# A change to a kernel

A Trainium2 kernel in Tile. Each change is traced through the code before it is run; then its result is given, and at the end why.

## The inputs

From the reference program:

~~~python
D_MODEL = 1024
BATCH = 1
SEQ = 256
DEPTH = 1
DEC_BATCH = 8
DEC_SEQ = 1
PAST_LEN = 1024
PAGE_SIZE = 128
MIX_WIDTH = D_MODEL
H_RET = 8
D_RET = MIX_WIDTH // (2 * H_RET)
H_ATT = 8
D_HEAD = MIX_WIDTH // (2 * H_ATT)
RET_W = H_RET * D_RET
ATT_W = H_ATT * D_HEAD
H_IDX = 8
D_IDX = 64
TOPK_MAX = 256
N_EXPERTS = 32
TOP_K = 4
D_FF = D_MODEL
SWIGLU_LIMIT = 7.0
SWIGLU_ALPHA = 1.702
ROPE_THETA = 10000.0
EPS = 1e-6
CHUNK = 128
Q_BLOCK = 128
IN_COLS = 4 * RET_W + 3 * ATT_W + H_IDX * D_IDX + D_IDX + H_IDX
kernel_name = 'hymba_retention_dsa_moe_adaln_step'
F32 = jnp.float32
_drawn_inputs = setup_inputs
def setup_inputs(seed: int = 0) -> dict:
    key = jax.random.key(seed)
    ks = jax.random.split(key, 32)
    n_pages = PAST_LEN // PAGE_SIZE
    n_used = DEC_BATCH * n_pages
    n_pool = n_used + n_used // 4
    def nrm(k, shape, scale):
        return jax.random.normal(k, shape, F32) * scale
    page_table = jax.random.permutation(ks[0], n_pool)[:n_used].reshape(DEC_BATCH, n_pages).astype(jnp.int32)
    return {
        'x_prompt': nrm(ks[1], (BATCH, SEQ, D_MODEL), 1.0),
        'x_sample': nrm(ks[2], (DEC_BATCH, DEC_SEQ, D_MODEL), 1.0),
        'cache_k': nrm(ks[3], (DEPTH, n_pool, PAGE_SIZE, H_ATT, D_HEAD), 1.0),
        'cache_v': nrm(ks[4], (DEPTH, n_pool, PAGE_SIZE, H_ATT, D_HEAD), 1.0),
        'cache_idx_k': nrm(ks[5], (DEPTH, n_pool, PAGE_SIZE, D_IDX), 1.0),
        'state_ret': nrm(ks[6], (DEPTH, DEC_BATCH, H_RET, D_RET, D_RET), 1.0),
        'page_table': page_table,
        'c_prompt': nrm(ks[7], (BATCH, D_MODEL), 1.0),
        'c_sample': nrm(ks[8], (DEC_BATCH, D_MODEL), 1.0),
        'ada_w': nrm(ks[9], (DEPTH, D_MODEL, 6 * D_MODEL), 0.5 * D_MODEL ** -0.5),
        'ada_b': nrm(ks[10], (DEPTH, 6 * D_MODEL), 0.02),
        'norm1_w': 1.0 + nrm(ks[11], (DEPTH, D_MODEL), 0.02),
        'w_in': nrm(ks[12], (DEPTH, D_MODEL, IN_COLS), D_MODEL ** -0.5),
        'q_norm_w': 1.0 + nrm(ks[13], (DEPTH, D_HEAD), 0.02),
        'k_norm_w': 1.0 + nrm(ks[14], (DEPTH, D_HEAD), 0.02),
        'idx_k_norm_w': 1.0 + nrm(ks[15], (DEPTH, D_IDX), 0.02),
        'ret_gn_w': 1.0 + nrm(ks[16], (DEPTH, RET_W), 0.02),
        'w_out': nrm(ks[17], (DEPTH, MIX_WIDTH, D_MODEL), MIX_WIDTH ** -0.5),
        'norm2_w': 1.0 + nrm(ks[18], (DEPTH, D_MODEL), 0.02),
        'router_w': nrm(ks[19], (DEPTH, D_MODEL, N_EXPERTS), D_MODEL ** -0.5),
        'router_b': nrm(ks[20], (DEPTH, N_EXPERTS), 0.01),
        'w_gate_up': nrm(ks[21], (DEPTH, N_EXPERTS, D_MODEL, 2 * D_FF), D_MODEL ** -0.5),
        'b_gate_up': nrm(ks[22], (DEPTH, N_EXPERTS, 2 * D_FF), 0.01),
        'w_down': nrm(ks[23], (DEPTH, N_EXPERTS, D_FF, D_MODEL), D_FF ** -0.5),
        'b_down': nrm(ks[24], (DEPTH, N_EXPERTS, D_MODEL), 0.01),
    }
def setup_inputs(seed=0):
    import zlib
    import numpy as np
    out = dict(_drawn_inputs(seed))
    spreads = {}
    factors = {'cache_k': 3.323,
     'cache_idx_k': 2.851,
     'q_norm_w': 8.0,
     'k_norm_w': 8.236,
     'idx_k_norm_w': 2.908,
     'ret_gn_w': 7.647,
     'router_b': 9.304,
     'b_gate_up': 28.694,
     'b_down': 35.625,
     'norm2_w': 3.842}
    for name, (base, spread) in spreads.items():
        noise = np.random.default_rng([zlib.crc32(name.encode()), seed]).standard_normal(out[name].shape)
        drawn = base * np.exp(spread * noise) if base else spread * noise
        out[name] = __import__('jax').numpy.asarray(drawn.astype(out[name].dtype))
    for name, factor in factors.items():
        out[name] = (out[name] * factor).astype(out[name].dtype)
    return out
~~~

## The kernel

This version passes the check below. Parts that the changes do not touch are left out, as marked.

~~~python
import math
from contextlib import ExitStack
import numpy as np
import concourse.bass as bass
import concourse.tile as tile
from concourse import mybir
from concourse._compat import with_exitstack
F32 = mybir.dt.float32
BF16 = mybir.dt.bfloat16
I32 = mybir.dt.int32
AF = mybir.ActivationFunctionType
ALU = mybir.AluOpType
AX = mybir.AxisListType
PSUM = bass.MemoryType.PSUM
D = 1024
NPAGE, PAGE = 8, 128
PAST = NPAGE * PAGE
KTOP_P, KTOP_S = 64, 256
NE, CAP = 32, 64
EPS = 1e-6
BIG = 1.0e30
PADV = -3.0e38
RING, RING2 = 5, 8
SPILL_AT = 15
def _consts():
# ... lines 26 to 29 left out
    def rot(pos):
        inv = np.power(f(10000.0), -np.arange(0, 64, 2, dtype=f) / f(64)).astype(f)
        a = pos.astype(f)[:, None] * inv[None, :]
        a = np.concatenate([a, a], -1)
        s = np.sin(a)
        s[:, :32] *= -1
        return np.cos(a).astype(f), s.astype(f)
    cp, sp = rot(np.arange(256))
    cs, ss = rot(np.full(128, PAST))
    c["cos"] = np.concatenate([cp[:128], cp[128:], cs], 1)
    c["sin"] = np.concatenate([sp[:128], sp[128:], ss], 1)
    lg = np.log1p(-np.power(f(2.0), -5.0 - np.arange(8, dtype=f))).astype(f)
    i = np.arange(128, dtype=f)
    rel = i[None, :] - i[:, None]
    dec = np.where(rel[:, None, :] >= 0, np.exp(np.maximum(rel, 0)[:, None, :] * lg[None, :, None]), 0).reshape(128, 1024)
    c["qdec"] = np.exp((i + 1)[:, None] * lg[None, :])
    c["kdec"] = np.exp((127 - i)[:, None] * lg[None, :])
# ... lines 47 to 58 left out
    c["kg8"] = (p % 8)[:, None]
    c["pidx"] = p[:, None]
    c["ones"] = np.ones((128, 128))
    c["hm"] = (t32[:, None] == np.arange(8)[None, :]) * 1.0
    c["bg"] = (np.arange(8)[None, None, :] == 4 * np.arange(2)[None, :, None] + g[:, None, None]).reshape(128, 16)
    c["pnm"] = ((np.arange(128) % 32)[None, None, :] == 4 * np.arange(2)[None, :, None] + g[:, None, None]).reshape(128, 256)
    c["bhm"] = ((t32 // 2)[:, None] == np.arange(8)[None, :]) & (t32[:, None] < 16)
    sr = np.zeros((128, 4, 2, 32))
    for pp in range(128):
        if t32[pp] < 16:
            sr[pp, g[pp], t32[pp] % 2, t32[pp] // 2] = 1
    c["srow"] = sr.reshape(128, 256)
    pers = {}
    pers["ident"] = np.eye(128)
# ... lines 73 to 75 left out
    pers["iota2"] = np.tile(io, 2)[None, :].repeat(128, 0)
    pers["iota256"] = np.arange(256)[None, :].repeat(128, 0)
    pers["rowp"] = (t32 == 0)[:, None].repeat(128, 1)
    pers["rows"] = ((t32 - 1)[:, None] == np.arange(32)[None, :]) & (t32[:, None] >= 1)
    pers["csel"] = np.zeros((128, 4, 32))
# ... lines 81 to 86 left out
    def pack(d):
        off, o, parts = {}, 0, []
        for k, v in d.items():
            v = np.asarray(v, f).reshape(128, -1)
            off[k] = (o, v.shape[1])
            o += v.shape[1]
            parts.append(v)
        return np.ascontiguousarray(np.concatenate(parts, 1)), off
    return pack(pers), pack(c), np.ascontiguousarray(dec, f)
@with_exitstack
def hybrid_step(ctx, tc, A, O, KP, KT, DEC, poff, toff, dbg=None, stop=None):
    nc = tc.nc
    dbg = dbg or {}
    V, S, G, T = nc.vector, nc.scalar, nc.gpsimd, nc.tensor
    def pool(name, bufs=1, space=None):
        kw = {} if space is None else {"space": space}
        return tc.tile_pool(name=name, bufs=bufs, **kw)
# ... lines 104 to 107 left out
    def wtile(src, shape):
        w = rings[wq[0] % len(rings)].tile([128, 2048], F32, name="w")
        n = int(np.prod(shape[1:]))
        v = w[:, :n]
        if len(shape) == 3:
            v = v.rearrange("p (a b) -> p a b", a=shape[1])
        nc.sync.dma_start(v, src)
        wq[0] += 1
        return v
    kp = per.tile([128, KP.shape[1]], F32, name="kp")
    S.dma_start(kp, KP)
    def P(n, rows=128):
        o, w = poff[n]
        return kp[:rows, o:o + w]
    ident = P("ident")
    x = per.tile([128, 3, D], F32, name="x")
    ada = per.tile([128, 3, 512], F32, name="ada")
    mixT = per.tile([128, 8, 288], F32, name="mixT")
    ones_b = per.tile([128, 128], BF16, name="ones_b")
    tri_b = per.tile([128, 128], BF16, name="tri_b")
    psx = ExitStack()
    ps = psx.enter_context(pool("ps", 1, PSUM))
    pre = ExitStack()
    prep = pre.enter_context(pool("pre"))
    b8 = pre.enter_context(pool("b8", 2))
    b4 = pre.enter_context(pool("b4", 4))
    b2 = pre.enter_context(pool("b2", 6))
    b1 = pre.enter_context(pool("b1", 8))
    kgp = pre.enter_context(pool("kgp", 6))
    def acc(name="acc"):
        return ps.tile([128, 512], F32, name="acc", bufs=4)
    def trp():
        return ps.tile([128, 512], F32, name="tr", bufs=3)
    def smp():
        return ps.tile([128, 512], F32, name="sm", bufs=1)
    kt_ = prep.tile([128, KT.shape[1]], F32, name="kt")
    S.dma_start(kt_, KT)
    def C(n, rows=128):
        o, w = toff[n]
        return kt_[:rows, o:o + w]
    def transpose(out, in_):
        k = in_.shape[0]
        T.transpose(out, in_, ident[:k, :k])
    cr = b4.tile([32, D], F32, name="t4")
# ... lines 152 to 154 left out
    adb = b8.tile([128, 2048], F32, name="t8")[:, :1536].rearrange("p (a b) -> p a b", a=3)
    G.memset(adb, 0.0)
    adn = b4.tile([128, D], F32, name="t4").rearrange("p (a b) -> p a b", a=2)
    G.memset(adn, 0.0)
    for j in range(4):
        ab = A["ada_b"]
        S.dma_start(adb[32 * j:32 * j + 9], bass.AP(tensor=ab.tensor, offset=ab.offset + 512 * j, ap=[[0, 9], [2048, 3], [1, 512]]))
    for q in range(2):
        for (w, n, j0) in (("norm1_w", 0, 2), ("norm2_w", 1, 0)):
            nw = A[w]
            S.dma_start(adn[32 * (j0 + q):32 * (j0 + q) + 9, n], bass.AP(tensor=nw.tensor, offset=nw.offset + 512 * q, ap=[[0, 9], [1, 512]]))
# ... lines 166 to 168 left out
    sg = b4.tile([32, D], F32, name="t4")
    S.activation(sg, cr, AF.Sigmoid)
    V.tensor_mul(sg, sg, cr)
    cT = prep.tile([128, 8, 32], F32, name="cT")
    pt = trp()
# ... lines 174 to 176 left out
    def ada_bank(b):
        pa = acc()
        for k in range(8):
            w = wtile(A["ada_w"][0, 128 * k:128 * k + 128, 2048 * b:2048 * b + 2048], [128, 2048])
            for j in range(4):
                T.matmul(pa[32 * j:32 * j + 32, :], cT[:, k, :], w[:, 512 * j:512 * j + 512],
                         start=(k == 0), stop=(k == 7))
        V.tensor_add(ada[:, b], pa, adb[:, b])
    def fold(b, n, j0):
        sl = slice(32 * j0, 32 * j0 + 64)
        V.scalar_tensor_tensor(ada[sl, b], ada[sl, b], 1.0, adn[sl, n], op0=ALU.add, op1=ALU.mult)
    ptab = A["page_table"]
    pt32 = prep.tile([128, 4], I32, name="pt32")
    for g in range(4):
        S.dma_start(pt32[:, g:g + 1], bass.AP(tensor=ptab.tensor, offset=ptab.offset + 16 * g, ap=[[1, 16], [0, 8], [1, 1]]))
    ptb = prep.tile([128, 64], I32, name="ptb")
    S.dma_start(ptb, bass.AP(tensor=ptab.tensor, offset=ptab.offset, ap=[[0, 128], [1, 64]]))
    ptf = prep.tile([128, 4], F32, name="ptf")
    V.tensor_copy(ptf, pt32)
    V.tensor_scalar(ptf, ptf, 8.0, C("kg8"), op0=ALU.mult, op1=ALU.add)
    gidx = prep.tile([128, 4], I32, name="gidx")
    V.tensor_copy(gidx, ptf)
    pay = prep.tile([128, 64, 2], BF16, name="pay")
    V.tensor_copy(pay[:, :, 0], ptb)
    V.tensor_copy(pay[:, :, 1], C("pidx").to_broadcast([128, 64]))
    iota_b = prep.tile([128, 256], BF16, name="iota_b")
    V.tensor_copy(iota_b, P("iota256"))
    V.memset(ones_b, 1.0)
    V.tensor_copy(tri_b, P("tri"))
    ikv = A["cache_idx_k"][0].rearrange("n (g k) d -> (n g) (k d)", g=8)
    def cached_index_keys(g2):
        o = b8.tile([128, 2048], F32, name="t8").rearrange("p (g q m) -> p g q m", g=2, q=8)
        for gg in range(2):
            t = b4.tile([128, D], F32, name="t4")
            g = 2 * g2 + gg
            G.indirect_dma_start(out=t, out_offset=None, in_=ikv,
                                 in_offset=bass.IndirectOffsetOnAxis(ap=gidx[:, g:g + 1], axis=0))
            for q0 in (0, 4):
                pt = trp()
# ... lines 216 to 218 left out
        return o
    ada_bank(0)
    fold(0, 0, 2)
    AB = prep.tile([128, 4, 128], F32, name="AB")
    pt = trp()
    for q in range(4):
        transpose(pt[:, 128 * q:128 * q + 128], ada[:, 0, 128 * q:128 * q + 128])
    V.tensor_copy(AB, pt.rearrange("p (a b) -> p a b", a=4))
    def rms(src, rows, n, scr):
        ss = prep.tile([128, 2], F32, name="rs", bufs=4)
        S.activation(scr, src, AF.Square, accum_out=ss[:rows, 0:1])
        S.activation(ss[:rows, 1:2], ss[:rows, 0:1], AF.Sqrt, bias=P("epsc", rows), scale=1.0 / n)
        r = prep.tile([128, 1], F32, name="rr", bufs=4)
        V.reciprocal(r[:rows], ss[:rows, 1:2])
        return r
    hT = prep.tile([128, 8, 288], F32, name="hT")
    xns = []
    for c in range(3):
        rows = 128 if c < 2 else 32
        xn = b4.tile([128, D], F32, name="t4")
# ... lines 239 to 241 left out
    for kk in range(4):
        pt = trp()
# ... lines 244 to 247 left out
        for u in range(2):
            k = 2 * kk + u
            j, q = divmod(k, 4)
            S.activation(hT[:, k, 0:256], pt[:, 256 * u:256 * u + 256], AF.Identity,
                         bias=AB[:, q, 32 * j:32 * j + 1], scale=AB[:, q, 64 + 32 * j:65 + 32 * j])
    G.memset(hT[:, :, 256:288], 0.0)
    pt = trp()
# ... lines 255 to 257 left out
    tm = prep.tile([128, 4, 2, 8], F32, name="tm")
# ... lines 259 to 265 left out
    if stop == "h":
        ada_bank(1)
        ada_bank(2)
        fold(2, 1, 0)
        nc.sync.dma_start(dbg["ada"], ada)
        pre.close()
        psx.close()
        return
    def t2():
        return b2.tile([128, 512], F32, name="t2")
    def t1():
        return b1.tile([128, 128], F32, name="t1")
    def t8():
        return b8.tile([128, 2048], F32, name="t8")
    def heads(ap, n):
        return ap.rearrange("p (h d) -> p h d", h=n)
    cosv = C("cos").rearrange("p (c d) -> p c d", c=3)
    sinv = C("sin").rearrange("p (c d) -> p c d", c=3)
    tab = {"one": (cosv, sinv)}
    nw = prep.tile([128, 3, 64], F32, name="nw")
    for n, w in enumerate(("q_norm_w", "k_norm_w", "idx_k_norm_w")):
        a = A[w]
        S.dma_start(nw[:, n], bass.AP(tensor=a.tensor, offset=a.offset, ap=[[0, 128], [1, 64]]))
        tc_, ts_ = prep.tile([128, 3, 64], F32, name="tc", bufs=4), prep.tile([128, 3, 64], F32, name="ts", bufs=4)
        bc = lambda ap, k: ap[:, None, :].to_broadcast([128, 3, k])
# ... lines 291 to 294 left out
    tc_, ts_ = prep.tile([128, 3, 64], F32, name="tc", bufs=4), prep.tile([128, 3, 64], F32, name="ts", bufs=4)
    G.tensor_scalar(tc_, cosv, 0.125, None, op0=ALU.mult)
    G.tensor_scalar(ts_, sinv, 0.125, None, op0=ALU.mult)
    tab["eighth"] = (tc_, ts_)
    def rope(out, z, which, c, n, scr):
        rows = z.shape[0]
        co, si = tab[which]
        t = scr()
        u = heads(t[:rows, :64 * n], n)
        def bc(a, lo, hi):
            return a[:rows, c, lo:hi][:, None, :].to_broadcast([rows, n, hi - lo])
        G.tensor_mul(u[:, :, 0:32], z[:, :, 32:64], bc(si, 0, 32))
        G.tensor_mul(u[:, :, 32:64], z[:, :, 0:32], bc(si, 32, 64))
        V.tensor_mul(out, z, bc(co, 0, 64))
        V.tensor_add(out, out, u)
    def head_norm(z, n, scr):
        rows = z.shape[0]
        t = scr()
        sq = heads(t[:rows, :64 * n], n)
        S.activation(sq, z, AF.Square)
        ss = prep.tile([128, 8], F32, name="hn", bufs=4)
        V.tensor_reduce(ss[:rows, :n], sq, axis=AX.X, op=ALU.add)
        S.activation(ss[:rows, :n], ss[:rows, :n], AF.Sqrt, bias=P("epsc", rows), scale=1.0 / 64)
        r = prep.tile([128, 8], F32, name="hr", bufs=4)
        V.reciprocal(r[:rows, :n], ss[:rows, :n])
        V.tensor_mul(z, z, r[:rows, :n, None].to_broadcast([rows, n, 64]))
# ... lines 321 to 334 left out
    win = A["w_in"][0].rearrange("(k p) n -> p k n", p=128)
    def zblock(col):
        w = [wtile(win[:, 4 * i:4 * i + 4, col:col + 512], [128, 4, 512]) for i in range(2)]
        return zmm(lambda k: w[k // 4][:, k % 4], 512)
    def qkt(name):
        return prep.tile([128, 4, 256], F32, name="qkT", bufs=3)
    def rowst():
        return prep.tile([128, 2, 512], F32, name="rows", bufs=3)
    def to_T(out, rows):
        pt = trp()
        for j in range(4):
            transpose(pt[:, 128 * j:128 * j + 128], rows[:, 128 * j:128 * j + 128])
        S.activation(out, pt.rearrange("p (j t) -> p j t", j=4), AF.Copy)
# ... lines 348 to 357 left out
    iq_s = prep.tile([128, 2, 64], F32, name="iq_s")
    rope(iq_s, heads(iq_s0, 2), "one", 2, 2, t1)
    pk, smk = zmm(lambda k: wi[k // 3][:, k % 3, 512:584], 72)
    ikT = prep.tile([128, 256], F32, name="ikT")
    iw = prep.tile([128, 2, 8], F32, name="iw")
    wsc = 8.0 ** -0.5 * 64.0 ** -0.5
    iks = prep.tile([32, 72], F32, name="iks")
    def ik_rows(z, rows, c):
        o = t1()[:rows, :].rearrange("p (e d) -> p e d", e=2)
        head_norm(z[:, None, :], 1, t1)
        rope(o[:, 0:1], z[:, None, :], "idx_k_norm_w", c, 1, t1)
        return o
# ... lines 370 to 376 left out
        pt = trp()
# ... lines 378 to 385 left out
    def sample_index():
        iqx = prep.tile([128, 8, 32], F32, name="iqx")
# ... lines 388 to 391 left out
        pt = trp()
# ... lines 393 to 402 left out
        pt = trp()
        transpose(pt[:, 0:32], wx)
        wsel = prep.tile([128, 8], F32, name="wsel")
# ... lines 406 to 408 left out
        for g2 in range(2):
# ... lines 410 to 415 left out
            rl = b4.tile([128, D], F32, name="t4")
# ... lines 417 to 422 left out
        pt = trp()
# ... lines 424 to 426 left out
        pr = t1()
        V.tensor_mul(heads(pr, 2), iq_s, rep[:, None, 0:64].to_broadcast([128, 2, 64]))
        s2 = prep.tile([128, 3, 2], F32, name="s2")
        V.tensor_reduce(s2[:, 0], heads(pr, 2), axis=AX.X, op=ALU.add)
        wj = t1()
        V.tensor_mul(wj[:, 0:8], rep[:, 64:72], C("hsel"))
        V.tensor_reduce(s2[:, 1], wj[:, 0:8].rearrange("p (j e) -> p e j", e=2), axis=AX.X, op=ALU.add)
        V.scalar_tensor_tensor(s2[:, 0], s2[:, 0], 0.0, s2[:, 1], op0=ALU.max, op1=ALU.mult)
        V.tensor_reduce(s2[:, 2, 0:1], s2[:, 0], axis=AX.X, op=ALU.add)
        V.tensor_scalar(wj[:, 8:16], C("selt"), s2[:, 2, 0:1], None, op0=ALU.mult)
        T.matmul(pcv[:, 8], C("e0"), wj[:, 8:16], start=True, stop=True)
        raw = prep.tile([128, 9, 8], F32, name="raw")
        V.tensor_copy(raw, pcv)
        sp = prep.tile([128, 9, 8], F32, name="spd")
        V.tensor_copy(sp[:, 0:8], raw[:, 0:8])
        V.tensor_scalar(sp[:, 8], raw[:, 8], C("padc"), None, op0=ALU.add)
        def count(s, thr):
            ge = prep.tile([128, 9, 8], BF16, name="ge", bufs=2)
            if thr is None:
                V.tensor_scalar(ge, s, 0.0, None, op0=ALU.is_ge)
            else:
                V.tensor_tensor(ge, s, thr[:, None, :].to_broadcast([128, 9, 8]), op=ALU.is_ge)
            pt = smp()
            T.matmul(pt[:, :72], ones_b, ge.rearrange("p c b -> p (c b)"), start=True, stop=True)
            n = prep.tile([128, 8], F32, name="cnt", bufs=2)
            V.tensor_reduce(n, pt[:, :72].rearrange("p (c b) -> p b c", c=9), axis=AX.X, op=ALU.add)
            return n
        n = count(sp, None)
        sig = prep.tile([128, 8], F32, name="sig")
        k2 = prep.tile([128, 8], F32, name="k2")
        V.tensor_scalar(sig, n, float(KTOP_S), None, op0=ALU.is_ge)
        V.tensor_scalar(k2, sig, float(2 * KTOP_S - PAST - 2), float(PAST + 2 - KTOP_S), op0=ALU.mult, op1=ALU.add)
        V.tensor_scalar(sig, sig, 2.0, -1.0, op0=ALU.mult, op1=ALU.add)
        sg_ = prep.tile([128, 9, 8], F32, name="sgn")
        V.tensor_mul(sg_, raw, sig[:, None, :].to_broadcast([128, 9, 8]))
        V.tensor_scalar(sg_[:, 8], sg_[:, 8], C("padc"), None, op0=ALU.add)
        cand = prep.tile([128, 8], I32, name="cand")
        V.memset(cand, 1 << 30)
        for bit in range(30, -1, -1):
            n = count(sg_, cand.bitcast(F32))
            rej = prep.tile([128, 8], I32, name="rej", bufs=2)
            V.tensor_tensor(rej, n, k2, op=ALU.is_lt)
            if bit:
                V.tensor_scalar(rej, rej, bit, 1 << (bit - 1), op0=ALU.logical_shift_left, op1=ALU.bitwise_xor)
            V.tensor_tensor(cand, cand, rej, op=ALU.bitwise_xor)
        thr = prep.tile([128, 8], F32, name="thr")
        V.tensor_mul(thr, cand.bitcast(F32), sig)
        ce = prep.tile([128, 9, 16], BF16, name="ce")
        tb = thr[:, None, :].to_broadcast([128, 9, 8])
        V.tensor_tensor(ce[:, :, 0:8], sp, tb, op=ALU.is_gt)
        V.tensor_tensor(ce[:, :, 8:16], sp, tb, op=ALU.is_equal)
        cef = ce.rearrange("p c b -> p (c b)")
        pt = trp()
        T.matmul(pt[:, :144], tri_b, cef, start=True, stop=False)
        for d in range(1, 9):
            T.matmul(pt[:, 16 * d:144], ones_b, cef[:, :144 - 16 * d], start=False, stop=(d == 8))
        for c in range(9):
            T.matmul(pt[:, 144:160], ones_b, cef[:, 16 * c:16 * c + 16], start=(c == 0), stop=(c == 8))
        px = prep.tile([128, 10, 16], F32, name="px")
        V.tensor_copy(px, pt[:, :160].rearrange("p (c b) -> p c b", c=10))
        need = prep.tile([128, 8], F32, name="need")
        V.tensor_scalar(need, px[:, 9, 0:8], -1.0, float(KTOP_S), op0=ALU.mult, op1=ALU.add)
        nb = need[:, None, :].to_broadcast([128, 9, 8])
        sel = prep.tile([128, 9, 8], BF16, name="sel")
        es = prep.tile([128, 9, 8], F32, name="es")
# ... lines 492 to 494 left out
        pos = prep.tile([128, 9, 8], F32, name="pos")
        V.tensor_tensor(pos, px[:, 0:9, 8:16], nb, op=ALU.min)
        V.tensor_add(pos, pos, px[:, 0:9, 0:8])
        V.scalar_tensor_tensor(pos, pos, 1.0, sel, op0=ALU.add, op1=ALU.mult)
        V.tensor_scalar(pos, pos, -1.0, None, op0=ALU.add)
        pt = trp()
        T.matmul(pt[:, 0:8], ones_b, sel[:, 8], start=True, stop=True)
        fl = prep.tile([128, 2, 8], F32, name="fl")
        fm = prep.tile([128, 2, 2], F32, name="fm")
# ... lines 504 to 508 left out
        for b in range(8):
            oh = b4.tile([128, 8, 256], BF16, name="t4")
# ... lines 511 to 516 left out
        rw = prep.tile([128, 16, 2], F32, name="rw")
        V.tensor_copy(rw, pr_[:, :32].rearrange("p (s e) -> p s e", e=2))
        rowi = prep.tile([128, 16], I32, name="rowi")
# ... lines 520 to 524 left out
    def qk_banks(nk, n, put):
        per_bank = 512 // nk
        for h0 in range(0, 4, per_bank):
            pb = [trp(), trp()]
            for i in range(per_bank):
                for e in range(2):
                    l, r = n(2 * (h0 + i) + e)
                    T.matmul(pb[e][:, nk * i:nk * i + nk], l, r, start=True, stop=True)
            for e in range(2):
                put(slice(2 * h0 + e, 2 * (h0 + per_bank), 2), pb[e].rearrange("p (i k) -> p i k", i=per_bank))
    for c in range(2):
        nk = 128 * (c + 1)
        rl = t8().rearrange("p (h k) -> p h k", h=8)
        def put(hs, pv):
            S.activation(rl[:, hs, :nk], pv, AF.Relu)
        qk_banks(nk, lambda h: (iqT[64 * (h % 2):64 * (h % 2) + 64, h // 2, 128 * c:128 * c + 128],
                                ikT[64 * (h % 2):64 * (h % 2) + 64, 0:nk]), put)
        sc = prep.tile([128, 256], F32, name="sc", bufs=2)[:, :nk]
# ... lines 543 to 545 left out
        for r in range(KTOP_P // 8):
            m8 = prep.tile([128, 8], F32, name="m8", bufs=2)
# ... lines 548 to 553 left out
    def normed(col, w, outp, outs):
# ... lines 555 to 567 left out
        o = prep.tile([128, 128], F32, name=w + "s")
# ... lines 569 to 572 left out
    def sample_rows(n, o):
        dst = O[n].rearrange("l b t h d -> (l b t) (h d)")
        for j in range(4):
            G.dma_start(dst[:, 128 * j:128 * j + 128], o[32 * j:32 * j + 8, :])
# ... lines 577 to 583 left out
    av_s = prep.tile([128, 128], F32, name="av_s")
    V.tensor_copy(av_s, sm[:, :128])
    sample_rows("v_sample", av_s)
    for c in range(2):
        nk = 128 * (c + 1)
        s = t8().rearrange("p (h k) -> p h k", h=8)
        def put(hs, pv):
            n = pv.shape[1]
            V.tensor_add(s[:, hs, :nk], pv, ams[c][:, None, :].to_broadcast([128, n, nk]))
        qk_banks(nk, lambda h: (aqT[64 * (h % 2):64 * (h % 2) + 64, h // 2, 128 * c:128 * c + 128],
                                akT[64 * (h % 2):64 * (h % 2) + 64, h // 2, 0:nk]), put)
        st = prep.tile([128, 3, 8], F32, name="st", bufs=2)
        V.tensor_reduce(st[:, 0], s[:, :, :nk], axis=AX.X, op=ALU.max)
        V.tensor_scalar(st[:, 0], st[:, 0], -0.125, None, op0=ALU.mult)
        for h in range(8):
            S.activation(s[:, h, :nk], s[:, h, :nk], AF.Exp, bias=st[:, 0, h:h + 1], scale=0.125, accum_out=st[:, 1, h:h + 1])
        V.reciprocal(st[:, 2], st[:, 1])
        for h in range(8):
            G.tensor_scalar(s[:, h, :nk], s[:, h, :nk], st[:, 2, h:h + 1], None, op0=ALU.mult)
        pT = [b4.tile([128, D], F32, name="t4").rearrange("p (h t) -> p h t", h=8) for _ in range(c + 1)]
# ... lines 604 to 616 left out
    def expand(rows):
        o = t2()
        V.tensor_mul(o.rearrange("p (j d) -> p j d", j=4), rows[:, None, :].to_broadcast([128, 4, 128]),
                     C("selg")[:, :, None].to_broadcast([128, 4, 128]))
        return o
    ck = A["cache_k"].rearrange("l n p h d -> (l n p) (h d)")
    cv = A["cache_v"].rearrange("l n p h d -> (l n p) (h d)")
    def gather(src, b, h):
        t = kgp.tile([128, 512], F32, name="kg")
        G.indirect_dma_start(out=t, out_offset=None, in_=src,
                             in_offset=bass.IndirectOffsetOnAxis(ap=rowi[:, 2 * b + h:2 * b + h + 1], axis=0))
        return t
    qkn = prep.tile([128, 2, 128], F32, name="qkn")
    pt = trp()
# ... lines 631 to 633 left out
    qx = prep.tile([128, 4, 8, 32], F32, name="qx")
# ... lines 635 to 639 left out
    for g2 in range(2):
        pS = acc()
        for h in range(2):
            kts = []
            for b in range(4):
# ... lines 645 to 648 left out
                kT = kgp.tile([128, 512], F32, name="kg")
# ... lines 650 to 660 left out
        s = prep.tile([128, 257], F32, name="ss_")
# ... lines 662 to 664 left out
        st = prep.tile([128, 3], F32, name="sst", bufs=2)
        V.tensor_reduce(st[:, 0:1], s, axis=AX.X, op=ALU.max)
        V.tensor_scalar(st[:, 0:1], st[:, 0:1], -0.125, None, op0=ALU.mult)
        S.activation(s, s, AF.Exp, bias=st[:, 0:1], scale=0.125, accum_out=st[:, 1:2])
# ... lines 669 to 672 left out
        pt = trp()
# ... lines 674 to 694 left out
    for c in range(2):
        z, o = t2(), t2()
        S.activation(z, rk_pc[c], AF.Copy)
        rope(heads(o, 8), heads(z, 8), "eighth", c, 8, t2)
        to_T(rkT[:, :, 128 * c:128 * c + 128], o)
        G.tensor_mul(heads(kd[:, c], 8), heads(o, 8), C("kdec")[:, :, None].to_broadcast([128, 8, 64]))
    z = t1()
    S.activation(z, rk_sm[:, :128], AF.Copy)
    rk_s = prep.tile([128, 128], F32, name="rk_s")
# ... lines 704 to 708 left out
    rv_s = prep.tile([128, 128], F32, name="rv_s")
    V.tensor_copy(rv_s, sm[:, :128])
    pc, sm = zblock(0)
    rqT = qkt("rqT")
    for c in range(2):
        z, o = t2(), t2()
        S.activation(z, pc[c], AF.Copy)
        rope(heads(o, 8), heads(z, 8), "one", c, 8, t2)
        to_T(rqT[:, :, 128 * c:128 * c + 128], o)
    z = t1()
    S.activation(z, sm[:, :128], AF.Copy)
    rq_s = prep.tile([128, 128], F32, name="rq_s")
# ... lines 721 to 723 left out
    for c in range(2):
        z = t2()
        S.activation(z, pc[c], AF.Sigmoid)
        V.tensor_mul(rg[:, c], pc[c], z)
    z = t1()
    S.activation(z, sm[:, :128], AF.Sigmoid)
    rg_s = prep.tile([128, 128], F32, name="rg_s")
    V.tensor_mul(rg_s, sm[:, :128], z)
    gnw = prep.tile([128, 512], F32, name="gnw")
    a = A["ret_gn_w"]
    S.dma_start(gnw, bass.AP(tensor=a.tensor, offset=a.offset, ap=[[0, 128], [1, 512]]))
    for c in range(2):
        G.tensor_mul(rg[:, c], rg[:, c], gnw)
    gnw_s = prep.tile([128, 128], F32, name="gnw_s")
    for j in range(4):
        S.dma_start(gnw_s[32 * j:32 * j + 32], bass.AP(tensor=a.tensor, offset=a.offset + 128 * j, ap=[[0, 32], [1, 128]]))
    def group_norm(o, gate, n, scr):
        rows = o.shape[0]
        m = prep.tile([128, 8], F32, name="gm", bufs=3)
        V.tensor_reduce(m[:rows, :n], o, axis=AX.X, op=ALU.add)
        V.tensor_scalar(m[:rows, :n], m[:rows, :n], 1.0 / 64, None, op0=ALU.mult)
        V.tensor_sub(o, o, m[:rows, :n, None].to_broadcast([rows, n, 64]))
        head_norm(o, n, scr)
        V.tensor_mul(o, o, gate)
    Sst = []
    for c in range(2):
# ... lines 750 to 754 left out
        s1 = prep.tile([128, 4, 64], F32, name="S1", bufs=2)
# ... lines 756 to 763 left out
    dec = b4.tile([128, D], F32, name="t4").rearrange("p (h i) -> p h i", h=8)
    S.dma_start(dec, DEC.rearrange("p (h i) -> p h i", h=8))
    for c in range(2):
        inn = b4.tile([128, D], F32, name="t4").rearrange("p (h i) -> p h i", h=8)
        def put(hs, pv):
            V.tensor_mul(inn[:, hs], pv, dec[:, hs])
# ... lines 770 to 790 left out
    def state_ap(a, j):
        return bass.AP(tensor=a.tensor, offset=a.offset + j * 8192, ap=[[64, 128], [32768, 8], [1, 64]])
# ... lines 793 to 795 left out
    pt = trp()
    transpose(pt[:, 0:128], rq_s)
    transpose(pt[:, 128:256], rk_s)
    rqk = prep.tile([128, 2, 128], F32, name="rqk")
    V.tensor_copy(rqk, pt[:, :256].rearrange("p (a b) -> p a b", a=2))
    qb = prep.tile([128, 4, 32], F32, name="qb")
# ... lines 802 to 809 left out
    ob = prep.tile([128, 64], F32, name="ob")
# ... lines 811 to 818 left out
    qs = prep.tile([128, 2], F32, name="qs")
    V.tensor_reduce(qs, heads(qk, 2), axis=AX.X, op=ALU.add)
# ... lines 821 to 827 left out
    pt = trp()
    transpose(pt[:, 0:128], o)
    V.tensor_copy(mixT[:, 0:4, 256:264], pt[:, :128].rearrange("p (j t) -> p j t", j=4)[:, :, 0:8])
    vx = b4.tile([128, D], F32, name="t4")
    V.tensor_mul(vx.rearrange("p (e t v) -> p e t v", e=2, t=8)[:, 0], rv_s[:, None, 0:64].to_broadcast([128, 8, 64]),
                 C("selt")[:, :, None].to_broadcast([128, 8, 64]))
    V.tensor_mul(vx.rearrange("p (e t v) -> p e t v", e=2, t=8)[:, 1], rv_s[:, None, 64:128].to_broadcast([128, 8, 64]),
                 C("selt")[:, :, None].to_broadcast([128, 8, 64]))
    for j in range(4):
        S.activation(st_[:, j], st_[:, j], AF.Copy, scale=C("g1s")[:, j:j + 1])
        pv = trp()
        for e in range(2):
            T.matmul(pv[64 * e:64 * e + 64, :], C("ones")[32 * j:32 * j + 32, 0:64], vx[32 * j:32 * j + 32, 512 * e:512 * e + 512],
                     start=True, stop=True, tile_position=(32 * j, 64 * e))
        for b in range(8):
            V.scalar_tensor_tensor(st_[:, j, b], pv[:, 64 * b:64 * b + 64], rqk[:, 1, 32 * j + b:32 * j + b + 1], st_[:, j, b],
                                   op0=ALU.mult, op1=ALU.add)
        G.dma_start(state_ap(O["ret_sample"], j), st_[:, j])
    ada_bank(1)
    ada_bank(2)
    fold(2, 1, 0)
    if stop == "mixp":
        nc.sync.dma_start(dbg["mixT"], mixT)
        pre.close()
        psx.close()
        return
    wo = A["w_out"][0].rearrange("(k p) n -> p k n", p=128)
    wot = [wtile(wo[:, 2 * k:2 * k + 2, :], [128, 2, D]) for k in range(4)]
    pre.close()
    lat = ctx.enter_context(pool("lat"))
    h2 = lat.tile([128, 2, D], F32, name="h2")
    accp = lat.tile([128, 2, D], F32, name="accp")
    accs = lat.tile([128, 512], F32, name="accs")
    biasT = lat.tile([128, 16, NE], F32, name="biasT")
    h2Ts = lat.tile([128, 8, 8], F32, name="h2Ts")
    comb = lat.tile([128, 3, NE], F32, name="comb")
    rankm = lat.tile([128, 2, NE], F32, name="rankm")
    cnt = lat.tile([128, NE], F32, name="cnt")
    cmax = lat.tile([128, 1], F32, name="cmax")
    cmi = lat.tile([128, 1], I32, name="cmi")
    gs = lat.tile([128, NE], F32, name="gs")
# ... lines 869 to 871 left out
    pre = ExitStack()
    prep = pre.enter_context(pool("pre3"))
    b4 = pre.enter_context(pool("b43", 5))
    def spread(b, j, out, sample):
        sl = slice(32 * j, 32 * j + 32)
        T.matmul(out, P("rows")[sl, :] if sample else P("rowp")[sl, :], ada[sl, b, :], start=True, stop=True,
                 tile_position=(32 * j, 0))
# ... lines 879 to 887 left out
    g1b = b4.tile([128, D], F32, name="t4")
    for n in range(2):
        pt = trp()
        spread(1, n, pt, False)
        S.activation(g1b[:, 512 * n:512 * n + 512], pt, AF.Copy)
    for c in range(2):
        t = b4.tile([128, D], F32, name="t4")
# ... lines 895 to 897 left out
    o4 = b4.tile([128, D], F32, name="t4")
    V.tensor_copy(o4[:, :256], sm[:, :256])
    t = b4.tile([128, D], F32, name="t4")[:32]
    gt = b4.tile([128, D], F32, name="t4")[:32]
    csel = P("csel").rearrange("p (j t) -> p j t", j=4)
    for n in range(2):
        pt = trp()
        spread(1, n, pt[:32, :], True)
        S.activation(gt[:, 512 * n:512 * n + 512], pt[:32, :], AF.Copy)
        pt = trp()
# ... lines 908 to 911 left out
    h2s = b4.tile([128, D], F32, name="t4")[:32]
# ... lines 913 to 923 left out
    h2T = prep.tile([128, 8, 288], F32, name="hT")
    for kk in range(4):
        pt = trp()
# ... lines 927 to 931 left out
    pt = trp()
# ... lines 933 to 941 left out
    rw_ = prep.tile([128, 8, NE], F32, name="rw_")
    S.dma_start(rw_, A["router_w"][0].rearrange("(k p) e -> p k e", p=128))
    rb = prep.tile([128, NE], F32, name="rb")
    a = A["router_b"]
    S.dma_start(rb, bass.AP(tensor=a.tensor, offset=a.offset, ap=[[0, 128], [1, NE]]))
    bd = b4.tile([128, D], F32, name="t4")[:NE]
    S.dma_start(bd, A["b_down"][0])
    bg = prep.tile([NE, 2048], F32, name="bg")
    S.dma_start(bg, A["b_gate_up"][0])
    for b in range(4):
        pt = trp()
# ... lines 953 to 955 left out
    selb = prep.tile([128, 3, NE], BF16, name="selb")
    G.memset(comb, 0.0)
    pl = smp()
    for c in range(3):
# ... lines 960 to 962 left out
        lg = prep.tile([128, 3, NE], F32, name="lg", bufs=3)
        V.tensor_add(lg[:rows, 0], pl[:rows, 32 * c:32 * c + 32], rb[:rows])
        m8 = prep.tile([128, 8], F32, name="m8", bufs=2)
        V.max(m8[:rows], lg[:rows, 0])
        mx = prep.tile([128, 3], F32, name="mx", bufs=3)
# ... lines 968 to 987 left out
    V.tensor_reduce(cmax, cnt, axis=AX.X, op=ALU.max)
    V.tensor_copy(cmi, cmax)
    cT2 = prep.tile([32, 3, 128], F32, name="cT2")
    pt = trp()
# ... lines 992 to 1000 left out
    pa = acc()
# ... lines 1002 to 1009 left out
    xgs = [lat.tile([128, 8, CAP], F32, name=f"xg{i}") for i in range(2)]
    for t in xgs:
        V.tensor_copy(t[:, :, 0:8], h2Ts)
    def expert(e, wg, wd, i, bias, rank, gate, gsc):
        oh = mp.tile([128, 2, 56], F32, name="oh")
        og = mp.tile([128, 2, 128], F32, name="og")
# ... lines 1016 to 1018 left out
        px = pm_.tile([128, 512], F32, name="px").rearrange("p (k t) -> p k t", k=8)
# ... lines 1020 to 1024 left out
        pg = [pm_.tile([128, 512], F32, name=f"pg{b}") for b in range(2)]
# ... lines 1026 to 1030 left out
        hs = mp.tile([128, 2, 512], F32, name="hs")
# ... lines 1032 to 1034 left out
        for b in range(2):
            pt = pm_.tile([128, 512], F32, name="pt", bufs=2)
            for q in range(4):
                transpose(pt[:, 128 * q:128 * q + 128], hs[:, b, 128 * q:128 * q + 128])
            t = mp.tile([128, 4, 2, 64], F32, name=f"hb{b}")
# ... lines 1040 to 1042 left out
        sg = mp.tile([128, 512], F32, name="sg")
        V.tensor_scalar(hb[0], hb[0], 7.0, None, op0=ALU.min)
        S.activation(sg, hb[0], AF.Sigmoid, scale=1.702)
        V.tensor_scalar(hb[1], hb[1], 7.0, -7.0, op0=ALU.min, op1=ALU.max)
        V.scalar_tensor_tensor(hb[1], hb[1], 1.0, hb[0], op0=ALU.add, op1=ALU.mult)
        V.tensor_mul(sg, sg, hb[1])
        at = sg.rearrange("p (q j t) -> p q j t", q=4, j=2)
        py = pm_.tile([128, 512], F32, name="py")
# ... lines 1051 to 1053 left out
        ys = mp.tile([128, 512], F32, name="ys")
        S.activation(ys, py, AF.Copy)
        pt = pm_.tile([128, 512], F32, name="pt", bufs=2)
        for c in range(2):
            transpose(pt[:, 128 * c:128 * c + 128], og[:, c])
        gT = mp.tile([128, 256], F32, name="gT")
# ... lines 1060 to 1062 left out
        for c in range(2):
            pz = [pm_.tile([128, 512], F32, name=f"pz{n}") for n in range(2)]
# ... lines 1065 to 1070 left out
    def spill():
        n = CAP - 8
        with tc.If(nc.values_load(cmi[0:1, 0:1], min_val=0, max_val=256) > n):
            rk = mp.tile([128, 2, NE], F32, name="rk", bufs=1)
            cf = mp.tile([128, NE], F32, name="cf", bufs=1)
            ci = mp.tile([128, NE], I32, name="ci", bufs=1)
            V.tensor_copy(rk, rankm)
            V.tensor_copy(cf, cnt)
            with tc.For_i(0, -(-256 // n) - 1, 1):
# ... lines 1080 to 1083 left out
                with tc.For_i(0, NE, 1) as ev:
                    left = nc.values_load(ci[0:1, bass.ds(ev, 1)], min_val=0, max_val=256)
                    with tc.If(left > 0):
                        col = mp.tile([128, 4], F32, name="col", bufs=1)
                        bcol = mp.tile([128, 16], F32, name="bcol", bufs=1)
# ... lines 1089 to 1104 left out
    for c in range(2):
        for n in range(2):
            sl = slice(512 * n, 512 * n + 512)
            pt = pm_.tile([128, 512], F32, name="pt", bufs=2)
            spread(2, 2 + n, pt, False)
            t = mp.tile([128, 512], F32, name="ys")
# ... lines 1111 to 1114 left out
    for n in range(2):
        sl = slice(512 * n, 512 * n + 512)
        pt = pm_.tile([128, 512], F32, name="pt", bufs=2)
        spread(2, 2 + n, pt[:32], True)
        t = mp.tile([128, 512], F32, name="ys")
        S.activation(t[:32], pt[:32], AF.Copy)
        py = pm_.tile([128, 512], F32, name="py")
# ... lines 1122 to 1125 left out
_OUTS = [((1, 256, 1024), "y_prompt"), ((8, 1, 1024), "y_sample"), ((1, 1, 256, 8, 64), "k_prompt"),
# ... lines 1127 to 1129 left out
def build(nc, inputs, debug=(), stop=None):
    arrays, A, O = {}, {}, {}
    for n, a in inputs.items():
        a = np.ascontiguousarray(a)
        arrays[f"in_{n}"] = a
        A[n] = nc.dram_tensor(f"in_{n}", a.shape, mybir.dt.from_np(a.dtype), kind="ExternalInput").ap()
    (kp, poff), (kt, toff), dec = _consts()
    arrays["const_p"], arrays["const_t"], arrays["const_d"] = kp, kt, dec
    DEC = nc.dram_tensor("const_d", dec.shape, F32, kind="ExternalInput").ap()
    KP = nc.dram_tensor("const_p", kp.shape, F32, kind="ExternalInput").ap()
    KT = nc.dram_tensor("const_t", kt.shape, F32, kind="ExternalInput").ap()
    for s, n in _OUTS:
        O[n] = nc.dram_tensor(f"out_{n}", s, F32, kind="ExternalOutput").ap()
    dbg = {n: nc.dram_tensor(f"dbg_{n}", s, F32, kind="ExternalOutput").ap() for n, s in debug}
    with tile.TileContext(nc) as tc:
        hybrid_step(tc, A, O, KP, KT, DEC, poff, toff, dbg=dbg, stop=stop)
    return arrays
def kernel(**inputs):
    import concourse.bacc as bacc
    from concourse.bass_utils import run_bass_kernel_spmd
    nc = bacc.Bacc("TRN2", target_bir_lowering=False, num_devices=1)
    arrays = build(nc, inputs)
    r = run_bass_kernel_spmd(nc, [arrays], core_ids=[0])
    return tuple(r.results[0][f"out_{n}"].reshape(s) for s, n in _OUTS)
~~~

## The check

Each version is built for the chip and then run in the instruction-level simulator with its race detector on. The run must end, and the outputs must be finite and agree with the reference within bounds. A version can fail by a data race, a semaphore race, a deadlock, NaN or inf, wrong values, a read of memory that it has not written, or a refusal by the build. The simulator fills memory that was never written with NaN and refuses most reads of bytes that still belong to an earlier tile. Tile gives a tile its slot at its first write; tiles of one tag take their slots in the order in which the code first writes them, while other ready work may be reordered; a deadlock over slots is found when the kernel is built.

## Change 1, to the kernel above

~~~diff
--- before.py
+++ after.py
@@ -56,6 +56,8 @@
     c["xm"] = (t32[:, None] % 4 == np.arange(4)[None, :]) * (t32[:, None] < 8) * 1.0
     c["e0"] = np.zeros((128, 128)); c["e0"][:, 0] = 1
     c["padc"] = np.where(p == 0, 0, PADV)[:, None]
+    o = np.array([[(1 << 30), 0x7F800000, 0x7F800000]] + [[1 << b, 2 << b, 3 << b] for b in range(28, -1, -2)], np.int32)
+    c["offs"] = o.reshape(1, -1).view(f).repeat(128, 0)
     c["kg8"] = (p % 8)[:, None]
     c["pidx"] = p[:, None]
     c["ones"] = np.ones((128, 128))
@@ -132,12 +134,12 @@
     b8 = pre.enter_context(pool("b8", 2))
     b4 = pre.enter_context(pool("b4", 4))
     b2 = pre.enter_context(pool("b2", 6))
-    b1 = pre.enter_context(pool("b1", 8))
+    b1 = pre.enter_context(pool("b1", 6))
     kgp = pre.enter_context(pool("kgp", 6))
     def acc(name="acc"):
         return ps.tile([128, 512], F32, name="acc", bufs=4)
     def trp():
-        return ps.tile([128, 512], F32, name="tr", bufs=3)
+        return ps.tile([128, 512], F32, name="tr", bufs=2)
     def smp():
         return ps.tile([128, 512], F32, name="sm", bufs=1)
     kt_ = prep.tile([128, KT.shape[1]], F32, name="kt")
@@ -152,17 +154,12 @@
     V.memset(cr, 0.0)
     S.dma_start(cr[0:1, :], A["c_prompt"])
     S.dma_start(cr[1:9, :], A["c_sample"])
-    adb = b8.tile([128, 2048], F32, name="t8")[:, :1536].rearrange("p (a b) -> p a b", a=3)
-    G.memset(adb, 0.0)
-    adn = b4.tile([128, D], F32, name="t4").rearrange("p (a b) -> p a b", a=2)
-    G.memset(adn, 0.0)
-    for j in range(4):
-        ab = A["ada_b"]
-        S.dma_start(adb[32 * j:32 * j + 9], bass.AP(tensor=ab.tensor, offset=ab.offset + 512 * j, ap=[[0, 9], [2048, 3], [1, 512]]))
-    for q in range(2):
-        for (w, n, j0) in (("norm1_w", 0, 2), ("norm2_w", 1, 0)):
-            nw = A[w]
-            S.dma_start(adn[32 * (j0 + q):32 * (j0 + q) + 9, n], bass.AP(tensor=nw.tensor, offset=nw.offset + 512 * q, ap=[[0, 9], [1, 512]]))
+    def ada_rows(w, cols):
+        t = b2.tile([128, 512], F32, name="t2")
+        G.memset(t, 0.0)
+        for j, col in cols:
+            S.dma_start(t[32 * j:32 * j + 9], bass.AP(tensor=w.tensor, offset=w.offset + col, ap=[[0, 9], [1, 512]]))
+        return t
     S.dma_start(x[:, 0:2, :], A["x_prompt"][0].rearrange("(c p) d -> p c d", p=128))
     V.memset(x[0:32, 2, :], 0.0)
     S.dma_start(x[0:8, 2, :], A["x_sample"].rearrange("b t d -> (b t) d"))
@@ -176,15 +173,17 @@
     V.tensor_copy(cT, pt[:, :256].rearrange("p (a b) -> p a b", a=8))
     def ada_bank(b):
         pa = acc()
+        bias = ada_rows(A["ada_b"], [(j, 2048 * b + 512 * j) for j in range(4)])
         for k in range(8):
             w = wtile(A["ada_w"][0, 128 * k:128 * k + 128, 2048 * b:2048 * b + 2048], [128, 2048])
             for j in range(4):
                 T.matmul(pa[32 * j:32 * j + 32, :], cT[:, k, :], w[:, 512 * j:512 * j + 512],
                          start=(k == 0), stop=(k == 7))
-        V.tensor_add(ada[:, b], pa, adb[:, b])
-    def fold(b, n, j0):
+        V.tensor_add(ada[:, b], pa, bias)
+    def fold(b, w, j0):
         sl = slice(32 * j0, 32 * j0 + 64)
-        V.scalar_tensor_tensor(ada[sl, b], ada[sl, b], 1.0, adn[sl, n], op0=ALU.add, op1=ALU.mult)
+        nw = ada_rows(A[w], [(j0, 0), (j0 + 1, 512)])
+        V.scalar_tensor_tensor(ada[sl, b], ada[sl, b], 1.0, nw[sl], op0=ALU.add, op1=ALU.mult)
     ptab = A["page_table"]
     pt32 = prep.tile([128, 4], I32, name="pt32")
     for g in range(4):
@@ -218,7 +217,7 @@
                 S.activation(o[:, gg, q0:q0 + 4], pt.rearrange("p (q m) -> p q m", q=4), AF.Copy)
         return o
     ada_bank(0)
-    fold(0, 0, 2)
+    fold(0, "norm1_w", 2)
     AB = prep.tile([128, 4, 128], F32, name="AB")
     pt = trp()
     for q in range(4):
@@ -266,7 +265,7 @@
     if stop == "h":
         ada_bank(1)
         ada_bank(2)
-        fold(2, 1, 0)
+        fold(2, "norm2_w", 0)
         nc.sync.dma_start(dbg["ada"], ada)
         pre.close()
         psx.close()
@@ -440,37 +439,41 @@
         sp = prep.tile([128, 9, 8], F32, name="spd")
         V.tensor_copy(sp[:, 0:8], raw[:, 0:8])
         V.tensor_scalar(sp[:, 8], raw[:, 8], C("padc"), None, op0=ALU.add)
-        def count(s, thr):
-            ge = prep.tile([128, 9, 8], BF16, name="ge", bufs=2)
+        def count(s, thr, n):
+            ge = prep.tile([128, 3, 9, 8], BF16, name="ge", bufs=2)
             if thr is None:
-                V.tensor_scalar(ge, s, 0.0, None, op0=ALU.is_ge)
+                V.tensor_scalar(ge[:, 0], s, 0.0, None, op0=ALU.is_ge)
             else:
-                V.tensor_tensor(ge, s, thr[:, None, :].to_broadcast([128, 9, 8]), op=ALU.is_ge)
-            pt = smp()
-            T.matmul(pt[:, :72], ones_b, ge.rearrange("p c b -> p (c b)"), start=True, stop=True)
-            n = prep.tile([128, 8], F32, name="cnt", bufs=2)
-            V.tensor_reduce(n, pt[:, :72].rearrange("p (c b) -> p b c", c=9), axis=AX.X, op=ALU.add)
-            return n
-        n = count(sp, None)
+                V.tensor_tensor(ge, s[:, None].to_broadcast([128, 3, 9, 8]), thr[:, :, None, :].to_broadcast([128, 3, 9, 8]), op=ALU.is_ge)
+            pt = ps.tile([128, 512], F32, name="th", bufs=1)
+            T.matmul(pt[:, :72 * n], ones_b, ge.rearrange("p i c b -> p (i c b)")[:, :72 * n], start=True, stop=True)
+            c = prep.tile([128, 3, 8], F32, name="cnt", bufs=2)
+            V.tensor_reduce(c[:, :n], pt[:, :72 * n].rearrange("p (i c b) -> p i b c", i=n, c=9), axis=AX.X, op=ALU.add)
+            return c
+        n = count(sp, None, 1)
         sig = prep.tile([128, 8], F32, name="sig")
         k2 = prep.tile([128, 8], F32, name="k2")
-        V.tensor_scalar(sig, n, float(KTOP_S), None, op0=ALU.is_ge)
+        V.tensor_scalar(sig, n[:, 0], float(KTOP_S), None, op0=ALU.is_ge)
         V.tensor_scalar(k2, sig, float(2 * KTOP_S - PAST - 2), float(PAST + 2 - KTOP_S), op0=ALU.mult, op1=ALU.add)
         V.tensor_scalar(sig, sig, 2.0, -1.0, op0=ALU.mult, op1=ALU.add)
         sg_ = prep.tile([128, 9, 8], F32, name="sgn")
         V.tensor_mul(sg_, raw, sig[:, None, :].to_broadcast([128, 9, 8]))
         V.tensor_scalar(sg_[:, 8], sg_[:, 8], C("padc"), None, op0=ALU.add)
-        cand = prep.tile([128, 8], I32, name="cand")
-        V.memset(cand, 1 << 30)
-        for bit in range(30, -1, -1):
-            n = count(sg_, cand.bitcast(F32))
-            rej = prep.tile([128, 8], I32, name="rej", bufs=2)
-            V.tensor_tensor(rej, n, k2, op=ALU.is_lt)
-            if bit:
-                V.tensor_scalar(rej, rej, bit, 1 << (bit - 1), op0=ALU.logical_shift_left, op1=ALU.bitwise_xor)
-            V.tensor_tensor(cand, cand, rej, op=ALU.bitwise_xor)
+        offs = C("offs").rearrange("p (t i) -> p t i", i=3).bitcast(I32)
+        pref = prep.tile([128, 8], I32, name="pref")
+        V.memset(pref, 0)
+        for t in range(16):
+            bit = 30 - 2 * t
+            cand = prep.tile([128, 3, 8], I32, name="cand", bufs=2)
+            V.tensor_tensor(cand, offs[:, t, :, None].to_broadcast([128, 3, 8]), pref[:, None, :].to_broadcast([128, 3, 8]), op=ALU.bitwise_or)
+            n = count(sg_, cand.bitcast(F32), 3)
+            V.tensor_tensor(n, n, k2[:, None, :].to_broadcast([128, 3, 8]), op=ALU.is_ge)
+            up = prep.tile([128, 8], I32, name="up", bufs=2)
+            with nc.allow_low_precision("counts up to 3"):
+                V.tensor_reduce(up, n.rearrange("p i b -> p b i"), axis=AX.X, op=ALU.add)
+            V.scalar_tensor_tensor(pref, up, bit, pref, op0=ALU.logical_shift_left, op1=ALU.bitwise_or)
         thr = prep.tile([128, 8], F32, name="thr")
-        V.tensor_mul(thr, cand.bitcast(F32), sig)
+        V.tensor_mul(thr, pref.bitcast(F32), sig)
         ce = prep.tile([128, 9, 16], BF16, name="ce")
         tb = thr[:, None, :].to_broadcast([128, 9, 8])
         V.tensor_tensor(ce[:, :, 0:8], sp, tb, op=ALU.is_gt)
@@ -584,6 +587,7 @@
     av_s = prep.tile([128, 128], F32, name="av_s")
     V.tensor_copy(av_s, sm[:, :128])
     sample_rows("v_sample", av_s)
+    ada_bank(1)
     for c in range(2):
         nk = 128 * (c + 1)
         s = t8().rearrange("p (h k) -> p h k", h=8)
@@ -708,6 +712,8 @@
         S.activation(rv[:, c], pc[c], AF.Copy)
     rv_s = prep.tile([128, 128], F32, name="rv_s")
     V.tensor_copy(rv_s, sm[:, :128])
+    ada_bank(2)
+    fold(2, "norm2_w", 0)
     pc, sm = zblock(0)
     rqT = qkt("rqT")
     for c in range(2):
@@ -843,9 +849,6 @@
             V.scalar_tensor_tensor(st_[:, j, b], pv[:, 64 * b:64 * b + 64], rqk[:, 1, 32 * j + b:32 * j + b + 1], st_[:, j, b],
                                    op0=ALU.mult, op1=ALU.add)
         G.dma_start(state_ap(O["ret_sample"], j), st_[:, j])
-    ada_bank(1)
-    ada_bank(2)
-    fold(2, 1, 0)
     if stop == "mixp":
         nc.sync.dma_start(dbg["mixT"], mixT)
         pre.close()
~~~

### Trace

1. The diff in order.
- `_consts` adds `offs`, 16 by 3 int32 patterns viewed as fp32.
- Pool `b1` goes from 8 to 6 slots, and `tr` from 3 to 2 banks.
- `adb` and `adn` go; `ada_rows` makes `t2` tiles in `b2`.
- `ada_bank` and `fold` take their rows from `ada_rows`.
- `count` handles three thresholds and uses a new PSUM tag `th`.
- The 31-trip bit search becomes 16 trips with `pref`, `cand` and `up`.
- `ada_bank(1)` moves before prompt attention. `ada_bank(2)` and its fold move before `zblock(0)`.

2. PSUM banks. `acc` has 4, `tr` 2, `sm` 1 and `th` 1, which makes 8, the number of banks per partition. Before it was 4+3+1. The count matmul writes 72*3 = 216 fp32 columns, 864 bytes, inside one 2 KiB bank. Closed.

3. Can two `tr` banks lock? `qk_banks` takes `pb = [trp(), trp()]`, fills both, then `put` reads both before the next pair. With nk=128, the pair at h0=0 uses slots 0 and 1; nk=256 has trips h0=0 and h0=2, and the second pair waits only on the reads of the first. The printed `to_T`, `pv = trp()` and `spread` uses keep one tile at a time. Nothing printed holds three. Several `trp` users have bodies left out, partly in `sample_index` and the attention loops, so those cannot be counted.

4. `b1` at 6. Printed uses: `pr` and `wj` together; `ik_rows` holds `o` plus one scratch tile for `head_norm` and then one for `rope`; `z` and `rope` scratch elsewhere. None reaches six. `normed` and `zmm` are left out.

5. `ada_rows`. `G.memset(t, 0.0)` writes all 128 partitions by 512. DMAs then write partitions 32j..32j+8. For b=0, j=3 the offset is 1536; for b=2, j=3 it is 4096+1536 = 5632, ending at 6144, the size of `ada_b`. The old source was `512*j` with step 2048 over b, the same elements. For `norm1_w` and j0=2, groups 2 and 3 receive columns 0 and 512; `sl` is 64:128 and `nw[sl]` reads exactly those, zeros included. For `norm2_w`, j0=0 gives 0:64. Memset and DMA touch the same tile, so Tile draws the edge. Both SBUF inputs of the fold start on the same partition. Closed.

6. Is a `t2` slot withheld by the bias tile? `bias` is first written before the eight weight loads and read by `tensor_add(ada[:, b], pa, bias)` inside the same call. It takes one of six slots, and no other `t2` is requested in between. The fold adds another after it. Closed.

7. Moved banks: is an `acc` bank available? Before `ada_bank(1)`, `av_s` is copied from `sm`; the handling of the prompt values is partly left out. Before `ada_bank(2)`, the loop ends with `S.activation(rv[:, c], pc[c], AF.Copy)` and `rv_s` is copied. `rk_pc` was read in the earlier loop. Then `zblock(0)` begins. One bank is needed for each call. The weight tiles are requested and consumed in the same program order, eight per call, and the total before `wot` is unchanged, so the ring index there is unchanged. `cT` lives in `prep` until `pre.close()`. `ada[:, 1]` is first read in `spread`, later. Closed on the printed lines.

8. Constants. `range(28,-1,-2)` has 15 values, so with the first row there are 16 rows and 48 columns. 3<<28 = 0x30000000 and 0x7F800000 both fit int32. `view(f)` keeps bits, provided that `f` is np.float32, as `dtype=f` suggests. `pack` converts fp32 to fp32. `C("offs").rearrange(...).bitcast(I32)` has shape [128,16,3]. The bytes arrive with the `kt_` DMA.

9. Search by hand. At t=0, bit=30 and the candidates are 0x40000000 and twice +inf. No finite score is >= inf, so those counts are 0, below k2 of 256 or 770. `up` is 0 or 1, and `pref` gets bit 30 as before. At t=1, bit 28, the candidates are pref plus 1, 2 or 3 times 2^28; counts fall as thresholds rise, so `up` is the largest accepted digit. At t=8, bit=14, digits cover bits 14 and 15. At t=15, bit=0, the shift is by zero and the row is [1,2,3]. The result is the largest pattern whose count reaches k2, which the old loop also yields. Could a later candidate be NaN? Only with pref at 0x7F000000, thus scores near 1.7e38. The pad is -3e38 and is never accepted. Closed for values.

10. Is the deliberate inf harmful? It sits in a constant that is loaded and in `cand.bitcast(F32)`, then feeds only `is_ge`, whose output is 0 or 1. No arithmetic takes it, and no output can carry it. Whether a finiteness check on operands would object is not shown; this stays a real risk.

11. Shapes and engines. `ge` is [128,3,9,8]. `s[:, None]` has steps 0,8,1 and `thr[:, :, None, :]` has 8,0,1: three free dims, fitting the 3-D form. With n=1 only `ge[:, 0]` is written, and the matmul reads `[:, :72]`, exactly those. The reduce input "p i b c" is [128,3,8,9] with output [128,3,8]. `n` is then compared in place. The second reduce gives [128,8] int32 under `allow_low_precision`, sums 0..3.

12. `scalar_tensor_tensor(pref, up, bit, pref, shift, or)`. All tensors are int32 in SBUF. The Trainium skill's page on DVE scalar operands says that bit-vector mode passes raw bits and treats an immediate as a raw pattern. The passing code used an integer immediate in `tensor_scalar`; how this builder encodes one here is not shown. If it encodes the same, `up<<bit` is exact. The element-aligned in-place update of `pref` is ordered through Tile.

13. Space. Growth: `offs` 192 B, `ge` 2*288 = 576, `cnt` 2*64 = 128, `cand` 192-32 = 160, `pref` 32, in all 1088 B; `b1` gives back 2*512 = 1024. Net growth is 64 B. The total cannot be formed because tiles are left out.

14. Weighing. No certain fault follows. The riskiest new access is the comparison against +inf from `offs`, closed for values because `is_ge` returns zero there and k2 is at least 256. After it come the integer immediate and the unseen `trp` users. The forecast is a pass, with non-finite data on the way as the chief alternative.

Verdict before the run: it passes the check (chance of passing: 66 in 100).

### Result

The version produced NaN or inf.

~~~text
NonfiniteError: const_t has 256 nonfinite elements, 0.11983223487118035%
~~~

## Trying a fix

Step 10 left this open as a real risk. `const_t` is the packed table that holds `offs`; its first row views 0x7F800000 as fp32 twice, and `repeat(128, 0)` makes 2*128 = 256 infinities, the message's count. A finite sentinel above every score is needed.

~~~diff
--- before.py
+++ after.py
@@ -57,5 +57,5 @@
     c["e0"] = np.zeros((128, 128)); c["e0"][:, 0] = 1
     c["padc"] = np.where(p == 0, 0, PADV)[:, None]
-    o = np.array([[(1 << 30), 0x7F800000, 0x7F800000]] + [[1 << b, 2 << b, 3 << b] for b in range(28, -1, -2)], np.int32)
+    o = np.array([[(1 << 30), 0x7F7FFFFF, 0x7F7FFFFF]] + [[1 << b, 2 << b, 3 << b] for b in range(28, -1, -2)], np.int32)
     c["offs"] = o.reshape(1, -1).view(f).repeat(128, 0)
     c["kg8"] = (p % 8)[:, None]
~~~

0x7F7FFFFF is the largest finite fp32, and every other row of `offs` is finite too. `pref` is zero at t=0, so both sentinels reach the comparison unchanged and count 0, below k2 of 256 or 770. No shape or byte count moves. What remains is what the first fault could hide: the integer immediate of `scalar_tensor_tensor`, two `tr` banks and the unprinted pool users. A pass is likelier than not. Chance of passing: 77 in 100.

The patched version passed the check.

The run confirms that a finite sentinel clears the message and that the integer immediate, the two `tr` banks and the pools hold under this check; the patched version was not run on a chip. The patch takes the inf out of the table and leaves the search's result the same for every score below 0x7F7FFFFF. It satisfies the check on `const_t`; by the printed code it removes no fault that a chip would meet. It adds no order and keeps the 16-trip search. It gives up only a sentinel above every finite score: one equal to 0x7F7FFFFF would now be counted.

## Why change 1 failed

The rule that decides the case comes from the message: the DRAM tensor `const_t`, which the kernel loads as F32 data, may hold no inf there, even if only a comparison ever uses it. Before the change, no threshold came from that table. The old search set `cand` with `V.memset(cand, 1 << 30)` and built each later candidate on the Vector engine.

A chip would likely not be harmed. By the printed code the inf reaches only the bitwise or, which by the Trainium skill's page on DVE scalar operands passes raw bits, and then the `is_ge` against finite scores. No run on a chip shows this.

The trace in hindsight. Step 10 found the right place. It argued that "no output can carry it", noted that a check on operands "is not shown", and left it as "a real risk". The stated check asks for finite outputs, but its list of failures names NaN or inf without limiting it to outputs, and `const_t` is a kernel input that carries the bits as F32 data. Step 14 then ranked this below a pass, though the constant's contents do not depend on any schedule.

Step 9 says "No finite score is >= inf", which is right for the values but does not settle finiteness. Its limit for a later NaN candidate is sound: only a prefix near 0x7F000000 reaches those patterns. Step 11 counts three free dimensions in the comparison, and the patched version passed with it. Steps 12 and 13 named the integer immediate and the space total as open; the patched version has the same lines, so neither was a second fault under this check.

To carry over. When a change stores integer bit patterns in an fp32 constant that is loaded from DRAM, decode every entry as fp32 and look for the all-ones exponent, with the sign bit clear or set. This check counts an inf there even if only a comparison ever uses it.
